# A change to a kernel

A Trainium2 kernel in raw Bass. Each change is traced through the code before it is run; then its result is given, and at the end why.

## The inputs

From the reference program:

~~~python
D_MODEL = 2048
BATCH = 1
SEQ = 256
DEPTH = 1
CONV_CH = 1024
CONV_K = 31
N_HEADS = 8
QK_NOPE = 128
QK_ROPE = 64
V_HEAD = 128
QK_HEAD = QK_NOPE + QK_ROPE
Q_LORA = 768
KV_LORA = 512
ATTN_CH = N_HEADS * V_HEAD
MIX_WIDTH = CONV_CH + ATTN_CH
IN_COLS = 2 * CONV_CH + Q_LORA + KV_LORA + QK_ROPE
ROPE_THETA = 10000.0
Q_BLOCK = 128
D_FF = ((8 * D_MODEL // 3 + 255) // 256) * 256
EPS = 1e-6
MIX_WIDTH_2 = D_MODEL
HEAD_DIM = 128
ATTN_WIDTH = MIX_WIDTH_2 // 2
ATTN_HEADS = ATTN_WIDTH // HEAD_DIM
KV_HEADS = 2
GQA_GROUP = ATTN_HEADS // KV_HEADS
WINDOW = 128
ATTN_BLOCK = 128
GLA_WIDTH = MIX_WIDTH_2 - ATTN_WIDTH
GLA_HEADS = 4
GLA_KEY_WIDTH = GLA_WIDTH // 2
GLA_DK = GLA_KEY_WIDTH // GLA_HEADS
GLA_DV = GLA_WIDTH // GLA_HEADS
GLA_DECAY_RANK = 16
GLA_GATE_NORMALIZER = 16.0
GLA_CHUNK = 64
D_FF_2 = 5632
CONV_WIDTH = 3
NORM_EPS = 1e-6
IN_TOTAL = sum(IN_WIDTHS)
_drawn_inputs = setup_inputs
def setup_inputs(seed=0):
    out = dict(first_inputs(seed))
    for name, value in second_inputs(seed + 1).items():
        if name != "x":
            out[name + "_2"] = value
    return out
def setup_inputs(seed=0):
    import zlib
    import numpy as np
    out = dict(_drawn_inputs(seed))
    spreads = {}
    factors = {'conv_ln_b': 3.958,
     'norm1_g_2': 5.277,
     'attn_q_norm_g_2': 8.0,
     'attn_k_norm_g_2': 8.0,
     'attn_sink_2': 8.0,
     'gla_ba_fwd_2': 7.547,
     'gla_ba_bwd_2': 7.451,
     'gla_out_norm_g_2': 8.0,
     'norm2_g_2': 5.915,
     'conv_b_2': 6.333}
    for name, (base, spread) in spreads.items():
        noise = np.random.default_rng([zlib.crc32(name.encode()), seed]).standard_normal(out[name].shape)
        drawn = base * np.exp(spread * noise) if base else spread * noise
        out[name] = __import__('jax').numpy.asarray(drawn.astype(out[name].dtype))
    for name, factor in factors.items():
        out[name] = (out[name] * factor).astype(out[name].dtype)
    return out
~~~

## The kernel

This version passes the check below. Parts that the changes do not touch are left out, as marked.

~~~python
from contextlib import ExitStack
import numpy as np
import concourse.bass as bass
from concourse import mybir
F32 = mybir.dt.float32
F32R = mybir.dt.float32r
I32 = mybir.dt.int32
ALU = mybir.AluOpType
ACT = mybir.ActivationFunctionType
X = mybir.AxisListType.X
P = 128
SEQ = 256
# ... lines 13 to 20 left out
CC = CONV // P
# ... lines 22 to 43 left out
QA, KA, VA, QG, KG, VG, GG, LR = 0, 1024, 1280, 1536, 2048, 2560, 3584, 4608
B2_ORDER = [9, 3, 4, 5, 6, 7, 2, 1, 8, 0]
NORM_WARM = 16, 12
START_WARM = 8, 10
GLA0, GLA_STEP = 51, 5
MIX_FILL = 78
HEAD_ORDER = [4, 5, 6, 7, 0, 1, 2, 3]
PAIR_ORDER = [2, 3, 0, 1]
OUT2_TILES = ([(2, i) for i in range(3)] + [(3, i) for i in range(3)] + [(2, 3), (3, 3)]
              + [(0, i) for i in range(4)] + [(1, i) for i in range(4)])
XT4_ORDER = [4, 5, 6, 7, 0, 1, 2, 3]
SHAPES = []
def _phase(blocks, tiles, width):
    start = len(SHAPES)
    SHAPES.extend([(kc, width(b)) for b in range(blocks) for kc in tiles])
    return start
LATW = Z1 // 3
T_IN1 = _phase(GATES + 3, [2] * 8, lambda b: NB if b < GATES else LATW)
T_UQ = _phase(3, [2] * 3, lambda b: NB)
T_UKV = _phase(4, [2] * 2, lambda b: NB)
T_OUT1 = _phase(8, [2] * 4, lambda b: NB)
OUT1_TILES = ([(n, i) for i in range(4) for n in range(2)] + [(n, i) for n in range(2, 4) for i in range(4)]
              + [(n, i) for n in range(4) for i in range(4)])
SLOTS = 14
SLOT_TILE0 = T_UKV + 2
SLOT_TAPS = [2, 5, 6, 6] + [8] * 7 + [5, 4, 4]
ATT_END = [7, 8, 12, 16]
LN_MEAN, LN_VAR, LN_SPREAD, MIX_VAR = 10, 12, 13, 21
T_FF1 = _phase(2 * FB, [2] * 8, lambda b: NB)
DN_TILES = [2] * 20 + [1] * 4
T_DN1 = _phase(4, DN_TILES, lambda b: NB)
T_IN2 = _phase(10, [2] * 8, lambda b: W2)
T_OUT2 = _phase(8, [2] * 4, lambda b: NB)
T_FF2 = _phase(2 * FB, [2] * 8, lambda b: NB)
DN2_PAIRS = FC // 2
T_DN2 = _phase(4, [2] * DN2_PAIRS, lambda b: NB)
T_END = len(SHAPES)
SEVEN = [[7, 10, 13, 16, 19], [3, 5, 7, 10, 13, 16, 19]]
SUM_PAIRS = [7, 10, 13, 16, 19, 3, 5]
SUM_AT = {6: 0, 8: 1, 11: 2, 14: 3, 17: 4, 20: 5, 21: 6}
def seven_count(g, p):
    return sum(q < p for q in SEVEN[g]) + (len(SEVEN[0]) if g else 0)
def dn2_tile(g, p, b):
    return T_DN2 + 2 * DN2_PAIRS * g + (2 * b + p if p < 2 else 2 * p + b)
def dn2_order(g):
    return [(0, 0), (1, 0), (0, 1), (1, 1)] + [(p, b) for p in range(2, DN2_PAIRS) for b in range(2)]
G_FF1 = 9
G_IN2 = G_FF1 + FB
G_FF2 = G_IN2 + 5
F_XT1, F_LAT, F_MIX1, F_XT2, F_FF1 = 0, 8, 13, 21, 29
F_XT3 = F_FF1
F_MIX2, F_XT4 = F_XT3 + 8, F_XT3 + 16
def tp_bank(F):
    return 4 + (F + (2 if F >= F_XT3 else 0)) % 4
GAINS = [("pre_mix_norm", KD), ("q_norm", QC), ("kv_norm", KVC), ("conv_b", CC), ("conv_ln_g", CC),
         ("conv_ln_b", CC), ("conv_out_norm", CC), ("attn_out_norm", CC), ("pre_ffn_norm", KD),
         ("norm1_g_2", KD), ("norm2_g_2", KD)]
G_AT, _n = {}, 0
for _name, _k in GAINS:
    G_AT[_name] = _n
    _n += _k
G_ROWS = _n
SMALL = len(GAINS) - 1 + 9
def build(nc, a, out):
    ctx = ExitStack()
    with ctx:
        def sb(name, shape, dt=F32):
            return ctx.enter_context(nc.sbuf_tensor(name, shape, dt))
        def overlay(tensors):
            inner = ExitStack()
            got = [inner.enter_context(nc.sbuf_tensor(n, s, d)) for n, s, d in tensors]
            inner.close()
            return got
        def sem(name):
            return ctx.enter_context(nc.semaphore(name))
        amax = sb("amax", [P, 2, 2, 4])
# ... lines 120 to 123 left out
        raw = sb("raw", [P, RING, 2, NB])
# ... lines 125 to 198 left out
        hi_ready, lo_ready, tile_used = sem("hi_ready"), sem("lo_ready"), sem("tile_used")
# ... lines 200 to 227 left out
        comb_ready, comb_hi, comb_split, comb_used = sem("comb_ready"), sem("comb_hi"), sem("comb_split"), sem("comb_used")
        sums_ready, sums_hi, sums_split = sem("sums_ready"), sem("sums_hi"), sem("sums_split")
        first_copied, extra_free = sem("first_copied"), sem("extra_free")
# ... lines 231 to 242 left out
        def dn2_extra(g, n):
            return ps[:, 4 * (1 - g) + n, :]
# ... lines 245 to 396 left out
        def _(pool):
            count = [0]
            def step(ins):
                count[0] += 1
                ins.then_inc(pool_step, 1)
                pool.wait_ge(pool_step, count[0])
# ... lines 403 to 422 left out
            def rotate(part):
                _, h0, n, _, _ = QK_PARTS[part]
# ... lines 425 to 431 left out
                pool.wait_ge(qk_normed, part + 1)
# ... lines 433 to 437 left out
                pool.tensor_tensor(x2, r4, r1, ALU.add).then_inc(rope_ready, 1)
                pool.wait_ge(rope_ready, part + 2)
# ... lines 440 to 451 left out
        def _(pe):
# ... lines 453 to 939 left out
            for g in range(32):
# ... lines 941 to 949 left out
                elif 0 <= (g - 4) // 2 < HEADS:
# ... lines 951 to 999 left out
            def dn2_seven(g, p):
                n, k = seven_count(g, p), SUM_PAIRS.index(p)
                first, last = p == SEVEN[g][0], p == SEVEN[g][-1]
                ca, cb = dn2_tile(g, p, 0), dn2_tile(g, p, 1)
                pe.wait_ge(lo_ready, ca + 1)
                three(dn2_extra(g, 0), a_half(p, 0, 0), in_ring(ca, 0), first, last)
# ... lines 1006 to 1010 left out
                three(dn2_extra(g, 3), a_sum(k, 0), combined(0), first, last)
                three(dn2_extra(g, 2), a_sum(k, 1), combined(1), first, last).then_inc(comb_used, 1)
                pe.wait_ge(comb_split, 2 * n + 2)
                three(dn2_extra(g, 1), a_sum(k, 2), combined(2), first, last)
                three(dn2_bank(g, 1, 0), a_half(p, 1, 1), combined(3), False, False).then_inc(comb_used, 1)
# ... lines 1016 to 1028 left out
            for g in range(2):
                for p, b in dn2_order(g):
# ... lines 1031 to 1034 left out
                    if g == 1 and (p, b) == (0, 0):
                        pe.wait_ge(extra_free, 1)
                    if g == 1 and (p, b) == (SEVEN[1][0], 0):
# ... lines 1038 to 1040 left out
                    if p not in SEVEN[g]:
                        dn2_plain(g, p, b)
                    elif b == 0:
# ... lines 1044 to 1046 left out
        def _(act):
            done = [0]
# ... lines 1049 to 1055 left out
            def hi_upto(n):
                for g in range(done[0], n):
                    split_hi(g, 0)
                done[0] = max(done[0], n)
# ... lines 1060 to 1063 left out
            def step(ins):
                count[0] += 1
                ins.then_inc(act_step, 1)
                act.wait_ge(act_step, count[0])
# ... lines 1068 to 1273 left out
            def y_squares(n, ts=range(TOK)):
# ... lines 1275 to 1281 left out
                elif len(ts) == 1:
# ... lines 1283 to 1339 left out
            done[0] = T_DN1
# ... lines 1341 to 1349 left out
            done[0] = T_IN2
# ... lines 1351 to 1418 left out
            def part_squares(part):
                name, h0, n, p, _ = QK_PARTS[part]
                in_sbuf(act, p, G_IN2)
                in_sbuf(act, p - 1, G_IN2)
                if part >= 2:
                    act.wait_ge(sq_done, 7)
                base = (0, 4, 0, 4)[part]
# ... lines 1426 to 1447 left out
                act.wait_ge(tp_ready, F + 1)
                if after is not None:
                    act.wait_ge(tile_used, after)
                act.activation(hT_hi[:, 2 * pair_at:2 * pair_at + 2, :], ps[:, bank, :].rearrange("p (c s) -> p c s", c=2),
                               ACT.Copy).then_inc(tp_hi, 1)
            for g in range(43, 80):
                h, k = gla_slot(g - 2)
                if g % 8 == 3 and g > 43:
                    z2_block(g // 8 - 1)
                if k == 0 and 1 <= h <= GH:
                    gla_squares(h - 1)
                if k == 1 and 0 <= h < GH:
                    k_copy(h)
                if g == 60:
                    part_squares(0)
                if g == 68:
                    part_squares(1)
                if g == 76:
                    act.wait_ge(kpe_ready, 4)
                    act.activation(kaT[:].rearrange("p g s -> p (g s)"), ps[:, 6, :], ACT.Copy).then_inc(kpe_ready, 1)
                    for p in (0, 5, 8):
                        in_sbuf(act, p, G_IN2)
                    act.activation(z2[:, :, GG:GG + 2 * NB], z2[:, :, GG:GG + 2 * NB], ACT.Silu).then_inc(gate2_ready, 1)
                hi_upto(T_IN2 + g + 2)
            for g in range(32):
                if 0 <= g - 2 - (MIX_FILL - 80) < 4:
                    n = g - 2 - (MIX_FILL - 80)
                    split_copy(F_MIX2 + n, 4 + n, tp_bank(F_MIX2 + n), T_IN2 + 77 + n)
                if g == 3:
                    z2_block(9)
                if g % 4 == 2 and g // 4 < 4:
                    p = g // 4
                    act.wait_ge(at_T, HEADS + p + 1)
                    if p >= 2:
                        act.wait_ge(at_S, HEADS + 2 * p - 2)
                    act.activation(att2_q[:, p % 2].rearrange("p k s -> p (k s)"), ps[:, 4, :], ACT.Copy).then_inc(at_qk, 1)
                if g == 3:
                    part_squares(2)
                    part_squares(3)
                if g % 2 == 1:
                    i = (g - 5) // 2
                    if 0 <= i < HEADS:
                        act.wait_ge(at_PT, HEADS + i + 1)
                        if i >= 2:
                            act.wait_ge(at_PV, HEADS + i - 1)
                        act.activation(att2_p[:, i % 2].rearrange("p k s -> p (k s)"), ps[:, 6, :], ACT.Copy).then_inc(at_pT, 1)
                    if g % 4 == 1 and 0 <= (g - 9) // 4 < 4:
                        p = (g - 9) // 4
                        split_copy(F_MIX2 + 4 + p, PAIR_ORDER[p], 4)
                    i = (g - 3) // 2
                    if 0 <= i < HEADS:
                        e, h = i % 2, HEAD_ORDER[i]
                        act.wait_ge(at_max, HEADS + i + 1)
                        if i >= 2:
                            act.wait_ge(at_PT, HEADS + i - 1)
                        for t in range(TOK):
                            act.activation(amax[:, e, t, 3:4], sinkb[:, h:h + 1], ACT.Exp, bias=amax[:, e, t, 2:3])
                        for t in range(TOK):
                            ins = act.activation(att2_s[:, e, t, :], ps[:, 5, t * SEQ:(t + 1) * SEQ], ACT.Exp,
                                                 bias=amax[:, e, t, 2:3], scale=float(HD) ** -0.5,
                                                 accum_out=asum[:, e, 0, t:t + 1])
                        ins.then_inc(at_exp, 1)
                i = (g - 6) // 2
                if g % 2 == 0 and 0 <= i < HEADS:
                    e, h = i % 2, HEAD_ORDER[i]
                    act.wait_ge(at_PV, HEADS + i + 1)
                    act.wait_ge(at_sum, HEADS + i + 1)
                    for t in range(TOK):
                        ins = act.activation(z2[:, t, h * HD:(h + 1) * HD],
                                             ps[:, 7, e * SEQ + t * HD:e * SEQ + (t + 1) * HD], ACT.Copy,
                                             scale=asum[:, e, 1, t:t + 1])
                    ins.then_inc(at_out, 1)
                if g >= 29:
# ... lines 1521 to 1563 left out
                copy2(j, 0)
                hidden_hi(j - 1)
                hi_tiles(T_FF2, 16 * j, 11, 16)
            done[0] = T_DN2
            hi_upto(T_DN2 + 2)
            center2(FB - 1, 0)
            hi_upto(T_DN2 + 3)
            copy2(FB - 1, 1)
            hi_upto(T_DN2 + 6)
            silu2(FB - 1)
            hi_upto(T_DN2 + 8)
            center2(FB - 1, 1, val_end)
            hi_upto(T_DN2 + 11)
            hidden_hi(FB - 1)
            hi_upto(T_DN2 + 12)
            def second_chunk_hi(c):
                s = c % RING
                act.wait_ge(raw_landed[s], landed(c, 0))
                act.wait_ge(tile_used, c - RING + 1)
                act.activation(w_hi[:, s, 1, :], raw[:, s, 1, :], ACT.Copy).then_inc(hi_ready, 1)
            def sums_round(k):
                act.wait_ge(sums_ready, k + 1)
                hi = s_hi0 if k < 4 else s_hi1
                act.activation(hi[:, k % 4], a_sums[:], ACT.Copy).then_inc(sums_hi, 1)
            def comb_round(n):
                for i in range(2):
                    act.wait_ge(comb_ready, 2 * n + i + 1)
                    act.activation(w_comb_hi[:, 2 * i:2 * i + 2, :], w_comb[:, 2 * i:2 * i + 2, :], ACT.Copy).then_inc(comb_hi, 1)
            for g in range(2):
                for p, b in dn2_order(g):
                    c = dn2_tile(g, p, b)
                    if c < T_DN2 + 12:
                        continue
                    if b == 1 and p in SEVEN[g]:
                        second_chunk_hi(c)
                    else:
                        split_hi(c, 0)
                    if g == 0 and b == 1 and p in SUM_AT:
                        sums_round(SUM_AT[p])
                    if b == 1 and p in SEVEN[g]:
                        comb_round(seven_count(g, p))
                    if b == 1 and p == SEVEN[g][-1]:
                        act.wait_ge(comb_used, 2 * seven_count(g, p) + 2)
                        act.activation(w_comb[:, 0, :], dn2_extra(g, 0), ACT.Copy).then_inc(first_copied, 1)
        @block.vector
        def _(dve):
            done = [0]
            count = [0]
            def split_lo(c0, step):
                kc, width = SHAPES[c0]
                s = c0 % RING
                dve.wait_ge(hi_ready, c0 + 1 + step)
                dve.tensor_tensor(w_lo[:, s, :kc, :width], raw[:, s, :kc, :width],
                                  w_hi[:, s, :kc, :width].bitcast(F32), ALU.subtract).then_inc(lo_ready, 1)
            def lo_upto(n):
                for g in range(done[0], n):
                    split_lo(g, 0)
                done[0] = max(done[0], n)
            def lo_tiles(c0, step, lo, hi):
                for g in range(c0 + lo, c0 + hi):
                    split_lo(g, step)
            def step(ins):
                count[0] += 1
                ins.then_inc(dve_step, 1)
                dve.wait_ge(dve_step, count[0])
            def fill_lo(F, hi, lo, k, gain=None, apart=0):
                b = tp_bank(F)
                for i in range(2):
                    if apart and i == 0:
                        dve.wait_ge(first_hi, apart)
                    else:
                        dve.wait_ge(tp_hi, F + 1)
                    if apart and i:
                        b = tp_bank(F + 2)
                    src = ps[:, b, i * SEQ:(i + 1) * SEQ]
                    h = hi[:, k + i, :].bitcast(F32)
                    if gain:
                        at = G_AT[gain[0]] + gain[1] + i
                        ins = dve.scalar_tensor_tensor(out=lo[:, k + i, :], in0=src, scalar=gains[:, at:at + 1],
                                                       in1=h, op0=ALU.mult, op1=ALU.subtract)
# ... lines 1644 to 1648 left out
            def mean_sq(name, width, src=None):
                dve.tensor_scalar(r_of(ms, name), r_of(ss, name) if src is None else src, 1.0 / width, EPS, ALU.mult,
                                  ALU.add).then_inc(ms_ready, 1)
# ... lines 1652 to 1690 left out
            step(dve.tensor_scalar(tt[1], tt[1], ROUND, None, ALU.add))
            step(dve.tensor_scalar(tt[1], tt[1], -ROUND, None, ALU.add))
            lo_upto(14)
            for c in (C1, C2, C3):
                step(dve.scalar_tensor_tensor(out=tt[0], in0=tt[1], scalar=-c, in1=tt[0], op0=ALU.mult, op1=ALU.add))
            dve.tensor_scalar(tt[0], tt[0], PI_IN, -PI_IN, ALU.min, ALU.max).then_inc(trig_arg, 1)
            tap = [0]
            def taps(n):
                for _ in range(n):
# ... lines 1700 to 1710 left out
                    dve.scalar_tensor_tensor(out=cv[:, c, :], in0=uT[:, c, j:j + SEQ],
                                             scalar=convw[:, j * CC + c:j * CC + c + 1], in1=cv[:, c, :],
                                             op0=ALU.mult, op1=ALU.add).then_inc(conv_tap, 1)
                    tap[0] += 1
            for g in range(16, 56):
# ... lines 1716 to 1718 left out
                if g == 23:
                    dve.wait_ge(trig_abs, 1)
                    dve.tensor_scalar(tt[2], tt[1], -1.0, float(np.pi / 2), ALU.mult, ALU.add).then_inc(trig_arg, 1)
# ... lines 1722 to 1730 left out
            dve.tensor_scalar(ms[:, at:at + 2], ss[:, at:at + 2], 1.0 / QL, EPS, ALU.mult, ALU.add)
            dve.tensor_scalar(ms[:, at + 2:at + 4], ss[:, at + 2:at + 4], 1.0 / KVL, EPS, ALU.mult,
                              ALU.add).then_inc(ms_ready, 1)
# ... lines 1734 to 1736 left out
            def rope(dst, src, half, heads, at, tmp):
# ... lines 1738 to 1745 left out
                return dve.tensor_tensor(dst[:, :, :, half:2 * half], dst[:, :, :, half:2 * half], t1, ALU.add)
# ... lines 1747 to 1770 left out
            def attn1_max(h):
# ... lines 1772 to 1775 left out
                step(dve.tensor_tensor(att1_s[:, e, :], ps[:, 5, 0:3 * P], mask1[:], ALU.add))
# ... lines 1777 to 1802 left out
            def chunk_sum(src):
                step(dve.tensor_tensor(lnsq[:, 0:4, :], src[:, 0:4, :], src[:, 4:8, :], ALU.add))
                step(dve.tensor_tensor(lnsq[:, 0:2, :], lnsq[:, 0:2, :], lnsq[:, 2:4, :], ALU.add))
                dve.tensor_tensor(lnsq[:, 0, :], lnsq[:, 0, :], lnsq[:, 1, :], ALU.add).then_inc(ln_dve, 1)
# ... lines 1807 to 1811 left out
            sums = ps[:, 4, 0:SEQ].unsqueeze(1).to_broadcast([P, CC // 2, SEQ])
            for f in range(2):
                half = cv[:, CC // 2 * f:CC // 2 * (f + 1), :]
                dve.scalar_tensor_tensor(out=half, in0=sums, scalar=-1.0 / CONV, in1=half, op0=ALU.mult,
                                         op1=ALU.add).then_inc(ln_centre, 1)
            lo_upto(T_OUT1 + 13)
            for f in range(2):
                c = CC // 2 * f
                dve.wait_ge(ln_square, f + 1)
                step(dve.tensor_tensor(lnsq[:, c:c + 2, :], lnsq[:, c:c + 2, :], lnsq[:, c + 2:c + 4, :], ALU.add))
                step(dve.tensor_tensor(lnsq[:, c, :], lnsq[:, c, :], lnsq[:, c + 1, :], ALU.add))
            dve.tensor_tensor(lnsq[:, 0, :], lnsq[:, 0, :], lnsq[:, CC // 2, :], ALU.add).then_inc(ln_dve, 1)
# ... lines 1824 to 1849 left out
            def conv_half(n, ts=range(TOK)):
                in_sbuf(dve, 14 + n)
                for t in ts:
# ... lines 1853 to 1857 left out
                    dve.scalar_tensor_tensor(out=y, in0=ps[:, 2 * (n % 2) + t, :], scalar=r_of(rstd, "conv", t, 1),
                                             in1=y, op0=ALU.mult, op1=ALU.add).then_inc(y_ready, 1)
# ... lines 1860 to 1873 left out
            def first_blocks_mean(name):
                sums = ss4.rearrange("p (t n) -> p t n", t=TOK)[:, :, 0:3]
                step(dve.tensor_reduce(r_of(ss, name), sums, X, ALU.add))
                step(dve.tensor_scalar(r_of(ms, name), r_of(ss, name), 1.0 / DM, EPS, ALU.mult, ALU.add))
# ... lines 1878 to 1903 left out
            def new_x(name, y, c_next, F, gain, last_gain, gain_at):
                dve.scalar_tensor_tensor(out=r_of(ms, name), in0=ss4.rearrange("p (t n) -> p t n", t=TOK)[:, :, 3],
                                         scalar=1.0 / DM, in1=r_of(ms, name), op0=ALU.mult, op1=ALU.add).then_inc(ms_ready, 1)
                for n in range(9):
# ... lines 1908 to 1911 left out
                    if n < 8:
                        for t in range(TOK):
                            x = x_sb[:, t, n * 2 * P:(n + 1) * 2 * P]
                            ins = dve.scalar_tensor_tensor(out=x, in0=y(t, n), scalar=r_of(rstd, name, t, 1), in1=x,
                                                           op0=ALU.mult, op1=ALU.add)
# ... lines 1917 to 1958 left out
            done[0] = T_DN1
# ... lines 1960 to 1975 left out
            done[0] = T_IN2
# ... lines 1977 to 1990 left out
            dve.wait_ge(gl_mm, 2)
            for d in range(2):
                for t in range(TOK):
                    g = gb[:, 0, d, t * NB:(t + 1) * NB]
                    ins = dve.tensor_scalar(g, ps[:, 4 + 2 * d + t, :], -1.0, None, ALU.mult)
            step(ins)
            lo_upto(T_IN2 + 20)
            for d in range(2):
                for t in range(TOK):
                    g = gb[:, 0, d, t * NB:(t + 1) * NB]
                    ins = dve.tensor_tensor(g, ps[:, 4 + 2 * d + t, :], g, ALU.min)
            ins.then_inc(gl_dve, 1)
            lo_upto(T_IN2 + 23)
            dve.wait_ge(gl_act, 3)
            for d in range(2):
                for t in range(TOK):
                    g = gb[:, 0, d, t * NB:(t + 1) * NB]
                    ins = dve.scalar_tensor_tensor(out=g, in0=ps[:, 4 + 2 * d + t, :], scalar=0.0, in1=g,
                                                   op0=ALU.min, op1=ALU.subtract)
            ins.then_inc(gl_dve, 1)
            lo_upto(T_IN2 + 32)
            dve.wait_ge(gl_act, 4)
            for d in range(2):
                b = gb[:, 1, d, :].rearrange("p (g s) -> p g s", s=CHUNK)
                ref, last = (CHUNK // 2, CHUNK - 1) if d == 0 else (CHUNK // 2 - 1, 0)
                for i, r in ((0, ref), (3, last)):
                    ins = dve.tensor_tensor(fac[:, d, i].rearrange("p h (c s) -> p (h c) s", s=CHUNK), b,
                                            b[:, :, r:r + 1].to_broadcast([P, GH * NCH, CHUNK]), ALU.subtract)
                ins.then_inc(fac_diff, 1)
                lo_upto(T_IN2 + 33 + d)
            lo_upto(T_IN2 + 38)
            dve.wait_ge(gl_act, 5)
            for d in range(2):
                dve.wait_ge(fac_exp, d + 1)
                for i, src in enumerate((qT2, kT2, qT2, kT2)):
                    ins = dve.tensor_tensor(fac[:, d, i], fac[:, d, i], src[:], ALU.mult)
                    if i % 2 == 0:
                        lo_upto(done[0] + 1)
                ins.then_inc(fac_ready, 1)
            def gla_mask(h):
                dve.wait_ge(g_AT, h + 1)
                if h >= 1:
                    dve.wait_ge(g_O, h)
                for d in range(2):
                    ins = dve.copy_predicated(at_sb[:], gmask[:, d, :].unsqueeze(1).to_broadcast([P, TOK, P]),
                                              ps[:, 4, 2 * d * P:2 * (d + 1) * P].rearrange("p (t s) -> p t s", t=TOK))
                    if d == 0:
                        step(ins)
                ins.then_inc(g_at, 1)
            def gla_states(h, d):
                dve.wait_ge(g_SS, 2 * h + d + 1)
                if h >= 1:
                    dve.wait_ge(g_O, h)
                for n in range(3):
                    c = n if d == 0 else 3 - n
                    new = gla_sum(d, c)
                    if n == 0:
                        ins = dve.tensor_copy(state[:, d, 0, :], new)
                    else:
                        ins = dve.scalar_tensor_tensor(out=state[:, d, n, :], in0=state[:, d, n - 1, :],
                                                       scalar=decay[:, d, h * NCH + c:h * NCH + c + 1], in1=new,
                                                       op0=ALU.mult, op1=ALU.add)
                    if n < 2:
                        step(ins)
                ins.then_inc(g_st, 1)
            def gla_out(h):
                dve.wait_ge(g_O, h + 1)
                dve.tensor_copy(z2[:, :, QG + h * DV:QG + (h + 1) * DV], ps[:, 5, :].rearrange("p (t n) -> p t n", t=TOK))\
                   .then_inc(g_o, 1)
            def part_norm(part):
                name, h0, n, _, gain = QK_PARTS[part]
                dve.wait_ge(late_landed, 16 * 7)
                dve.wait_ge(rstd_ready, r_count(name))
                for t in range(TOK):
                    for h in range(n):
                        q = z2[:, t, (h0 + h) * HD:(h0 + h + 1) * HD]
                        ins = dve.scalar_tensor_tensor(out=q, in0=q, scalar=r_of(rstd, name, t * n + h, 1),
                                                       in1=gqk[:, gain, :], op0=ALU.mult, op1=ALU.mult)
                ins.then_inc(qk_normed, 1)
            step(dve.memset(at_sb[:], 0.0))
            for g in range(42, 80):
# ... lines 2072 to 2081 left out
                if g == 63:
                    part_norm(0)
# ... lines 2084 to 2086 left out
                if g == 71:
                    part_norm(1)
# ... lines 2089 to 2104 left out
                        dve.tensor_tensor(o, o, z2[:, :, GG + h * DV:GG + (h + 1) * DV], ALU.mult).then_inc(mix2_ready, 1)
                lo_upto(T_IN2 + g + 2)
            def split_rest(F, pair_at, bank):
                dve.wait_ge(tp_hi, F + 1)
                dve.tensor_tensor(hT_lo[:, 2 * pair_at:2 * pair_at + 2, :], ps[:, bank, :].rearrange("p (c s) -> p c s", c=2),
                                  hT_hi[:, 2 * pair_at:2 * pair_at + 2, :].bitcast(F32), ALU.subtract).then_inc(tp_free, 1)
            def half_add(end, b, sem_done):
                dve.wait_ge(tile_used, end)
                x = x_sb[:, :, cols(b)]
                p = 2 * (b % 2)
                dve.tensor_tensor(x, ps[:, p:p + 2, :], x, ALU.add).then_inc(sem_done, 1)
            for g in range(32):
                if 0 <= g - 2 - (MIX_FILL - 80) < 4:
                    n = g - 2 - (MIX_FILL - 80)
                    split_rest(F_MIX2 + n, 4 + n, tp_bank(F_MIX2 + n))
                i = (g - 3) // 2
                if g % 2 == 1 and 0 <= i < HEADS:
                    e, h = i % 2, HEAD_ORDER[i]
                    dve.wait_ge(at_S, HEADS + i + 1)
                    if i >= 2:
                        dve.wait_ge(at_out, HEADS + i - 1)
                    step(dve.tensor_tensor(ps[:, 5, P:3 * P], ps[:, 5, P:3 * P], mask2[:, P:3 * P], ALU.add))
                    step(dve.tensor_reduce(amax[:, e, :, 0:1], ps[:, 5, :].rearrange("p (t s) -> p t s", t=TOK), X, ALU.max))
                    step(dve.tensor_scalar(amax[:, e, :, 1:2], amax[:, e, :, 0:1], float(HD) ** -0.5, sinkb[:, h:h + 1],
                                           ALU.mult, ALU.max))
                    dve.tensor_scalar(amax[:, e, :, 2:3], amax[:, e, :, 1:2], -1.0, None, ALU.mult).then_inc(at_max, 1)
                i = (g - 4) // 2
                if g % 2 == 0 and 0 <= i < HEADS:
                    e = i % 2
                    dve.wait_ge(at_exp, HEADS + i + 1)
                    step(dve.tensor_tensor(asum[:, e, 1, :], asum[:, e, 0, :], amax[:, e, :, 3], ALU.add))
                    dve.reciprocal(asum[:, e, 1, :], asum[:, e, 1, :]).then_inc(at_sum, 1)
                if g == 4:
                    dve.wait_ge(sq_done, 10)
                    mean_sq("qb", HD)
                    mean_sq("qc", HD)
                if g in (5, 6):
                    part_norm(g - 3)
                if g % 4 == 1 and 0 <= (g - 9) // 4 < 4:
                    p = (g - 9) // 4
                    split_rest(F_MIX2 + 4 + p, PAIR_ORDER[p], 4)
                if g % 4 == 2 and 1 <= g // 4 <= 4:
                    half_add(T_OUT2 + 4 * (g // 4), g // 4 - 1, half_added)
                if g == 24:
                    half_add(T_OUT2 + 23, 2, x_new)
                if g == 26:
                    half_add(T_OUT2 + 24, 3, x_new)
                if g == 30:
                    half_add(T_OUT2 + 28, 0, x_new)
                if g >= 29:
                    fill_lo(F_XT4 + g - 29, hT_hi, hT_lo, 2 * XT4_ORDER[g - 29], ("norm2_g_2", 2 * XT4_ORDER[g - 29]))
                lo_upto(min(T_OUT2 + g + 2, T_FF2))
            fill_lo(F_XT4 + 3, hT_hi, hT_lo, 2 * XT4_ORDER[3], ("norm2_g_2", 2 * XT4_ORDER[3]))
            lo_upto(T_FF2 + 1)
            half_add(T_OUT2 + 32, 1, x_new)
            for n in range(4, 8):
                lo_upto(T_FF2 + n - 1)
                fill_lo(F_XT4 + n, hT_hi, hT_lo, 2 * XT4_ORDER[n], ("norm2_g_2", 2 * XT4_ORDER[n]))
            lo_upto(T_FF2 + 10)
            dve.wait_ge(sq_done, 11)
            mean_sq("x3", DM)
            lo_upto(T_FF2 + 12)
            dve.wait_ge(gemm_free[0], G_FF2 + 1)
            for n in range(4):
                lo_upto(T_FF2 + 13 + n)
                ins = turn_strips(gate_T[:], raw_s, 4 * n, 4 * n + 4)
            ins.then_inc(gate_turned, 1)
            def value_strips(j, dst, n):
                if n == 0:
                    dve.wait_ge(gemm_free[1], G_FF2 + 1 + j)
                ins = turn_strips(dst[:], raw_s, 4 * n, 4 * n + 4)
                if n == 3:
                    ins.then_inc(value_turned, 1)
            def taps2(j, half, val=val_T):
                dst = cg if half == 0 else cval
                n = 0
                for f in range(2):
                    dve.wait_ge(ct_center, 4 * j + 2 * half + f + 1)
                    for c in range(2 * f, 2 * f + 2):
                        k = 4 * j + c + FC * half
                        src = val[:, c, :] if half else gate_T[:, c, :]
                        ins = dve.scalar_tensor_tensor(out=dst[:, c, 1:SEQ], in0=src[:, 0:SEQ - 1],
                                                       scalar=conv2[:, 0, bass.ts(k, 1)], in1=dst[:, c, 1:SEQ],
                                                       op0=ALU.mult, op1=ALU.add)
                        ins.then_inc(conv2_step, 1)
                    for c in range(2 * f, 2 * f + 2):
# ... lines 2191 to 2193 left out
                        ins = dve.scalar_tensor_tensor(out=dst[:, c, 0:SEQ - 1], in0=src[:, 1:SEQ],
                                                       scalar=conv2[:, 2, bass.ts(k, 1)], in1=dst[:, c, 0:SEQ - 1],
                                                       op0=ALU.mult, op1=ALU.add)
# ... lines 2197 to 2224 left out
            done[0] = T_DN2
# ... lines 2226 to 2239 left out
                                  ALU.subtract).then_inc(lo_ready, 1)
            def sums(k):
                p = SUM_PAIRS[k]
                step(dve.tensor_tensor(a_full[:].rearrange("p (c t) s -> p c (t s)", c=2), aT_hi[:, 2 * p:2 * p + 2, :].bitcast(F32),
                                       aT_lo[:, 2 * p:2 * p + 2, :].bitcast(F32), ALU.add))
                a11, a21, a12, a22 = (a_full[:, i, :] for i in range(4))
                s1, s3, s2, s4 = (a_sums[:, i, :] for i in range(4))
                dve.tensor_tensor(s3, a11, a21, ALU.subtract)
                step(dve.tensor_tensor(s1, a21, a22, ALU.add))
                step(dve.tensor_tensor(s2, s1, a11, ALU.subtract))
                dve.tensor_tensor(s4, a12, s2, ALU.subtract).then_inc(sums_ready, 1)
            def sums_rest(k):
                dve.wait_ge(sums_hi, k + 1)
                hi, lo = (s_hi0, s_lo0) if k < 4 else (s_hi1, s_lo1)
                dve.tensor_tensor(lo[:, k % 4], a_sums[:], hi[:, k % 4].bitcast(F32), ALU.subtract).then_inc(sums_split, 1)
            def combine(g, p):
                n = seven_count(g, p)
                sa, sb_ = dn2_tile(g, p, 0) % RING, dn2_tile(g, p, 1) % RING
                for b in range(2):
                    c = dn2_tile(g, p, b)
                    dve.wait_ge(raw_landed[c % RING], landed(c, 0))
                if n:
                    dve.wait_ge(comb_used, 2 * n - 1)
                t1, t3, t2, t4 = (w_comb[:, i, :] for i in range(4))
                dve.tensor_tensor(t1, raw[:, sb_, 0, :], raw[:, sa, 0, :], ALU.subtract)
                dve.tensor_tensor(t3, raw[:, sb_, 1, :], raw[:, sb_, 0, :], ALU.subtract).then_inc(comb_ready, 1)
                dve.wait_ge(comb_ready, 2 * n + 1)
                if n:
                    dve.wait_ge(comb_used, 2 * n)
                step(dve.tensor_tensor(t2, raw[:, sb_, 1, :], t1, ALU.subtract))
                dve.tensor_tensor(t4, raw[:, sa, 1, :], t2, ALU.subtract).then_inc(comb_ready, 1)
            def comb_rest(n):
                for i in range(2):
                    dve.wait_ge(comb_hi, 2 * n + i + 1)
                    dve.tensor_tensor(w_comb_lo[:, 2 * i:2 * i + 2, :], w_comb[:, 2 * i:2 * i + 2, :],
                                      w_comb_hi[:, 2 * i:2 * i + 2, :].bitcast(F32), ALU.subtract).then_inc(comb_split, 1)
            def extra_add(g):
                dve.wait_ge(first_copied, g + 1)
                x = [[x_sb[:, t, cols(2 * g + b)] for b in range(2)] for t in range(TOK)]
                u1, u2, u3, u4 = (w_comb[:, i, :] for i in range(4))
                dve.tensor_tensor(x[0][0], x[0][0], u1, ALU.add)
                step(dve.tensor_tensor(u2, dn2_extra(g, 1), u1, ALU.add))
                dve.tensor_tensor(u4, dn2_extra(g, 3), u2, ALU.add)
                step(dve.tensor_tensor(u3, dn2_extra(g, 2), u2, ALU.add))
                dve.tensor_tensor(x[0][1], x[0][1], u4, ALU.add)
                dve.tensor_tensor(x[1][0], x[1][0], u3, ALU.add)
                step(dve.tensor_tensor(u1, dn2_extra(g, 3), u3, ALU.add))
                dve.tensor_tensor(x[1][1], x[1][1], u1, ALU.add).then_inc(extra_free, 1)
            def half_row(g, t, b):
                x = x_sb[:, t, cols(2 * g + b)]
                return dve.tensor_tensor(x, dn2_bank(g, t, b), x, ALU.add)
            for g in range(2):
                for p, b in dn2_order(g):
                    c = dn2_tile(g, p, b)
                    if c < T_DN2 + 12:
# ... lines 2295 to 2302 stand in the diff
                        split_lo(c, 0)
# ... lines 2304 to 2309 stand in the diff
                    if g == 1 and (p, b) == (1, 0):
                        for n in range(2):
                            dve.wait_ge(tile_used, dn2_tile(0, DN2_PAIRS - 1, n) + 1)
                            half_row(0, 0, n)
                            half_row(0, 1, n).then_inc(row_y, 1)
            dve.wait_ge(first_half, 3)
            half_row(1, 0, 0)
            dve.wait_ge(first_half, 4)
            half_row(1, 0, 1).then_inc(row_y, 1)
            dve.wait_ge(tile_used, T_END - 2)
            half_row(1, 1, 0).then_inc(row_y, 1)
            dve.wait_ge(tile_used, T_END)
            half_row(1, 1, 1).then_inc(row_y, 1)
_INS = ["x", "positions", "pre_mix_norm", "w_in", "q_norm", "w_uq", "kv_norm", "w_ukv", "conv_w", "conv_b",
        "conv_ln_g", "conv_ln_b", "conv_out_norm", "attn_out_norm", "w_out", "post_mix_norm", "pre_ffn_norm",
        "w_gate", "w_up", "w_down", "post_ffn_norm", "norm1_g_2", "w_in_2", "attn_q_norm_g_2",
        "attn_k_norm_g_2", "attn_sink_2", "gla_wa2_fwd_2", "gla_ba_fwd_2", "gla_wa2_bwd_2", "gla_ba_bwd_2",
        "gla_out_norm_g_2", "w_out_2", "norm2_g_2", "w_up_2", "conv_w_2", "conv_b_2", "w_down_2"]
def inverse_frequencies():
    f = np.float32
    one = f(THETA) ** (-np.arange(0, ROPE, 2, dtype=f) / f(ROPE))
    two = f(1.0) / (f(THETA) ** (np.arange(HD // 2, dtype=f) / f(HD // 2)))
    return np.concatenate([one, two]).astype(f)[None, :]
def kernel(**inputs):
    import concourse.bacc as _bacc
    from concourse.bass_utils import run_bass_kernel_spmd as _run
    nc = _bacc.Bacc("TRN2", target_bir_lowering=False, num_devices=1)
    arrays = {f"in_{name}": np.ascontiguousarray(inputs[name]) for name in _INS}
    arrays["in_inv_freq"] = inverse_frequencies()
    aps = {name[3:]: nc.dram_tensor(name, v.shape, mybir.dt.from_np(v.dtype), kind="ExternalInput").ap()
           for name, v in arrays.items()}
    out = nc.dram_tensor("out_0", (1, SEQ, DM), F32, kind="ExternalOutput").ap()
    build(nc, aps, out)
    r = _run(nc, [arrays], core_ids=[0])
    return r.results[0]["out_0"]
~~~

## The check

Each version is built for the chip and then run in the instruction-level simulator with its race detector on. The run must end, and the outputs must be finite and agree with the reference within bounds. A version can fail by a data race, a semaphore race, a deadlock, NaN or inf, wrong values, a read of memory that it has not written, or a refusal by the build. The simulator fills memory that was never written with NaN and refuses most reads of bytes that still belong to an earlier tile.

## Change 1, to the kernel above

~~~diff
--- before.py
+++ after.py
@@ -2295,8 +2295,6 @@
                         continue
                     if b == 0 and g == 0 and p in SUM_AT:
                         sums(SUM_AT[p])
-                    if b == 0 and p in SEVEN[g]:
-                        combine(g, p)
                     if b == 1 and p in SEVEN[g]:
                         second_chunk_lo(c)
                     else:
@@ -2304,6 +2302,7 @@
                     if b == 1 and g == 0 and p in SUM_AT:
                         sums_rest(SUM_AT[p])
                     if b == 1 and p in SEVEN[g]:
+                        combine(g, p)
                         comb_rest(seven_count(g, p))
                     if b == 1 and p == SEVEN[g][-1] + 1:
                         extra_add(g)
~~~

### Trace

1. The diff, hunk by hunk.
   - Hunk 1 removes `combine(g, p)` from the vector queue at `b == 0`, where it stood ahead of the split of tile `ca`.
   - Hunk 2 puts the same call at `b == 1`, after `second_chunk_lo(c)` and `sums_rest`, directly before `comb_rest`.
   - Touched: `raw[:, sa]`, `raw[:, sb_]`, `w_comb`, and the semaphores `raw_landed`, `comb_used`, `comb_ready`, `dve_step`. No shape, bank or name changes.

2. Vector order at the first pair, g=0, p=7. `dn2_tile(0,7,0)` is T_DN2+14 and `dn2_tile(0,7,1)` is T_DN2+15; both pass the `c < T_DN2 + 12` filter.
   - Before: `combine` reads both chunks of both slots; `split_lo(T+14)` with `lo_ready`; `second_chunk_lo(T+15)` with `lo_ready`; `comb_rest(0)`.
   - After: `split_lo(T+14)`, `second_chunk_lo(T+15)`, both with `lo_ready`; then `combine`; then `comb_rest(0)`.
   So the four subtractions that read `raw` now stand behind the increments that say the tiles' raw bytes have been split.

3. Does the new order close a cycle? At b=1, ACT runs `second_chunk_hi`, needing `raw_landed` and `tile_used`, then any `sums_round`, then `comb_round(n)`, needing `comb_ready` 2n+1 and 2n+2. The vector queue needs `hi_ready` first, which ACT posts before `comb_round`. `sums` still runs at b=0, so `sums_ready` precedes `sums_rest`. `combine` needs `comb_used` 2n-1 and 2n, posted by PE for the preceding pair, from an already issued `comb_rest`. `comb_rest` then finds `comb_hi` coming from ACT. No engine waits on something behind its own blocked instruction in the printed lines.

4. Is `w_comb` overwritten too early? For n=1 (p=10), the wait `comb_used, 1` precedes t1 and t3, and `comb_used, 2` precedes t2 and t4. PE posts these after `comb_split`, which follows `comb_hi`, so ACT's and the vector engine's reads of the old rows are over. At the group boundary, `extra_add(0)` comes at p=20, b=1; `combine(1, 3)` is later on the same queue, behind `hi_ready` waits that follow, through ACT, from PE's wait on `extra_free`, as before. The write side holds.

5. Inside `combine`, t3 does not read t1; t2 reads t1 after `dve.wait_ge(comb_ready, 2 * n + 1)`; t4 reads t2 after `step`. The moved body keeps its own dependencies ordered.

6. What keeps the old contents of `raw[sa]` alive until `combine` has read them? Inside it, `dve.wait_ge(raw_landed[c % RING], landed(c, 0))` is a lower bound: it proves that the tile arrived, and a later refill also satisfies it. It does not hold off the next load.

7. What releases a raw slot? The load queue's wait is among the left-out lines. The printed lines narrow it: `second_chunk_hi` waits separately on both `raw_landed[s]` and `tile_used, c - RING + 1`. The second wait protects `w_hi` against PE, and would be needless if the load had already waited for that use. The last ordinary reader of `raw` is `split_lo`, whose increment is `lo_ready`. That makes `lo_ready` the likely release for tile c+RING.

8. Follow that for p=7. After `split_lo(T+14)`, `lo_ready` reaches T+15 and the load of tile T+14+RING into `raw[:, sa]` may begin. The vector queue must meanwhile wait for ACT's second chunk, run `second_chunk_lo`, and only then read `raw[:, sa, 0]` and `raw[:, sa, 1]`. Nothing orders that load against those reads. Slot `sb_` has the same gap after `lo_ready` T+16. The Trainium skill's DMA page says ordering comes from semaphore waits; the engines run independently of the rings.

9. Would a release on `tile_used` close it? PE uses `in_ring(ca, 0)` after `pe.wait_ge(lo_ready, ca + 1)`, ahead of the first `combined(0)` products. The lines posting `tile_used` are not shown, so this cannot be settled outright, but the direct ring products do not need `combine`. Only a release tied to `comb_ready` or later would cover the moved reads.

10. Middle and last trips: g=0, p=13 and g=1, p=3 have many tiles following, so their slots are refilled. At g=1, p=19, few tiles remain (two more pairs, p=20 and 21); a refill there depends on RING. The earlier pairs suffice.

11. Weighing: no deadlock and no misordered `w_comb` appears. The moved reads of `raw` fall after the increments that most plausibly free the slots, from the first seven-product pair on. Stale-slot values could follow, but the unordered DMA write against the vector read should be reported first. The forecast is a data race on `raw`, with doubt only over the unseen load wait.

Verdict before the run: it fails with a data race (chance of passing: 8 in 100).

### Result

The version failed with a data race.

~~~text
RaceCondition: Single-core race (core 0)
READ(raw) without proper synchronization with prior op WRITE(raw) that updates raw_landed3 to 2864, but this READ only waited on raw_landed3 >= 2848. The prior op is SDMA packets on HWDGE queue of SP (qSPDynamicHW) engines 0,1,2,3,4,5,6,7,8,9,10,11,12,13,14,15 (#747 on engine 0).
Prior Instruction I-1110 :  SP DMACopy wait:S[lo_ready]>=680 out=[dt.float32@raw_set+3072:[[4096, 128], [512, 2], [1, 512]]] in=[dt.float32@in_w_down_2_set+4718592:[[2048, 128], [262144, 2], [1, 512]]] queue=qSPDynamicHW mode=Copy oob_is_err=True cce_op=AluOpType.bypass single_packet=False ant_dge_precooked=True  update:S[raw_landed3]+=16
Current Instruction I-13073 : DVE TensorTensor wait:S[raw_landed0]>=2864 out=[dt.float32@w_comb_set:[[2048, 128], [1, 512]]] in=[dt.float32@raw_set:[[4096, 128], [1, 512]], dt.float32@raw_set+3072:[[4096, 128], [1, 512]]] op=AluOpType.subtract 
~~~

## Why change 1 failed

Another version passed the same check. Against the failing version (the hunks that bear on the fault; 6 others are left out):

~~~diff
--- before.py
+++ after.py
@@ -2293,24 +2296,29 @@
                     c = dn2_tile(g, p, b)
                     if c < T_DN2 + 12:
                         continue
-                    if b == 0 and g == 0 and p in SUM_AT:
-                        sums(SUM_AT[p])
+                    if b == 0 and (g, p) in SUM_AT:
+                        sums(SUM_AT[g, p])
+                    if b == 0 and p in SEVEN[g]:
+                        combine(g, p)
                     if b == 1 and p in SEVEN[g]:
                         second_chunk_lo(c)
                     else:
                         split_lo(c, 0)
-                    if b == 1 and g == 0 and p in SUM_AT:
-                        sums_rest(SUM_AT[p])
+                    if b == 1 and (g, p) in SUM_AT:
+                        sums_rest(SUM_AT[g, p])
                     if b == 1 and p in SEVEN[g]:
-                        combine(g, p)
                         comb_rest(seven_count(g, p))
-                    if b == 1 and p == SEVEN[g][-1] + 1:
-                        extra_add(g)
+                    part = 2 * (p - SEVEN[g][-1] - 3) + b - 1
+                    if part in range(4):
+                        extra_add(g, part)
                     if g == 1 and (p, b) == (1, 0):
                         for n in range(2):
                             dve.wait_ge(tile_used, dn2_tile(0, DN2_PAIRS - 1, n) + 1)
                             half_row(0, 0, n)
                             half_row(0, 1, n).then_inc(row_y, 1)
+            for part in range(2 * (18 - SEVEN[1][-1]) + 1, 4):
+                extra_add(1, part)
+            dve.wait_ge(extra_free, 2)
             dve.wait_ge(first_half, 3)
             half_row(1, 0, 0)
             dve.wait_ge(first_half, 4)
~~~

`combine` reads `raw[:, sa]` and `raw[:, sb_]`, and change 1 moved it behind the splits that post `lo_ready` for those slots.

The message fits the first pair, g=0, p=7. The loading DMA carries `wait:S[lo_ready]>=680`, so the split of tile 679 releases it. `raw` has 4096 elements per partition, 1024 per slot, hence four slots; offset 3072 is slot 3, and 679 % 4 = 3. The DMA's source offset 4718592 / 2048 is row 2304, chunk 18: p=9, b=0, tile T_DN2+18. That is four past T_DN2+14, p=7's first tile, so T_DN2 is 665.

After `split_lo` on 679, the load that takes `raw_landed3` to 2864 may run. The t1 subtraction, which reads slots 0 and 3, comes later, and its queue had waited only for 2848: a lower bound that a refill does not violate.

The passing version calls `combine(g, p)` at `b == 0`, before `split_lo(c, 0)`. Its reads then precede both increments on the in-order Vector queue: a cure, and the starting kernel's order.

The rule comes from the message's waits and the code. A chip is exposed as well: the DMA page makes the semaphore wait the ordering available, and this one no longer covers the read, so the next tile's weights can be read.

The trace in hindsight. The forecast was right. Steps 6 to 8 decided it: the landing wait is only a lower bound, and the reads follow `lo_ready`. 

Step 7 inferred the release from `second_chunk_hi` because the load lines are left out; `wait:S[lo_ready]>=680` confirms it, and step 8's count T+15 equals 680 with T_DN2 = 665. Step 9's doubt about a `tile_used` release is settled: the message shows the load waiting on `lo_ready`. Step 10's dependence on RING resolves too: with four slots, even g=1, p=19 is refilled, by p=21's tiles. The message names slot 3 only; the same gap for `sb_` is likely, not run.

To carry over. When a read of a ring slot moves on its engine's queue, check that it still precedes the increment that releases the slot to the loading DMA; a wait that the tile has landed does not hold off the next load.
